# A change to a kernel

A Trainium2 kernel in Tile. Each change is traced through the code before it is run; then its result is given, and at the end why.

## The inputs

From the reference program:

~~~python
D_MODEL = 2048
BATCH = 1
SEQ = 256
DEPTH = 1
CTX_LEN = 256
GRID_W = 64
D_S5 = 1024
S5_GROUP = 16
S5_GROUPS = D_S5 // S5_GROUP
S5_STATE = 64
S5_DIRS = 2
LAMBDA_RE_MAX = -1e-4
D_HY = 1024
HY_ORDER = 2
HY_DIRS = 2
HY_SHORT = 3
HY_EMB = 33
HY_BANDS = (HY_EMB - 1) // 2
HY_FF = 64
HY_TARGET = 1e-2
HY_FAST_PCT = 0.3
HY_SLOW_PCT = 1.5
N_BRANCH = 2
I_HY = D_S5
I_GA = D_S5 + (HY_ORDER + 1) * D_HY
I_GB = I_GA + D_MODEL
D_IN = I_GB + D_MODEL
D_FF = 5632
N_SUB = 3
N_MOD = 3
HALF_STEP = 0.5
RMS_EPS = 1e-6
kernel_name = "hybrid_s5_hyena_macaron_dit_layer"
~~~

The reference program's inputs, by name, type and shape:

~~~text
x: float32 [1, 256, 2048]
c: float32 [1, 2048]
ctx: float32 [1, 256, 2048]
c_ctx: float32 [2048]
w_ada: float32 [1, 2048, 18432]
b_ada: float32 [1, 18432]
norm_g: float32 [1, 3, 2048]
ffn_w_gate: float32 [1, 2, 2048, 5632]
ffn_w_up: float32 [1, 2, 2048, 5632]
ffn_w_down: float32 [1, 2, 5632, 2048]
w_in: float32 [1, 2048, 8192]
s5_lam_re: float32 [1, 2, 64, 64]
s5_lam_im: float32 [1, 2, 64, 64]
s5_log_dt: float32 [1, 2, 64]
s5_b_re: float32 [1, 2, 64, 64, 16]
s5_b_im: float32 [1, 2, 64, 64, 16]
s5_c_re: float32 [1, 2, 64, 16, 64]
s5_c_im: float32 [1, 2, 64, 16, 64]
s5_d: float32 [1, 1024]
hy_short_w: float32 [1, 3, 3072]
hy_short_b: float32 [1, 3072]
hy_w1: float32 [1, 33, 64]
hy_b1: float32 [1, 64]
hy_w2: float32 [1, 64, 64]
hy_b2: float32 [1, 64]
hy_w3: float32 [1, 64, 64]
hy_b3: float32 [1, 64]
hy_freq: float32 [1, 64]
hy_w_out: float32 [1, 64, 4096]
hy_bias: float32 [1, 2, 1024]
w_pa: float32 [1, 1024, 4096]
w_pb: float32 [1, 1024, 2048]
w_out: float32 [1, 2048, 2048]
final_g: float32 [2048]
~~~

## The kernel

This version passes the check below. Parts that the changes do not touch are left out, as marked.

~~~python
import itertools
import math
from contextlib import ExitStack
import numpy as np
import concourse.bass as bass
import concourse.tile as tile
from concourse import mybir
F32 = mybir.dt.float32
FR = mybir.dt.float32r
I32 = mybir.dt.int32
AF = mybir.ActivationFunctionType
ALU = mybir.AluOpType
AX = mybir.AxisListType
PSUM = bass.MemoryType.PSUM
DRAM = bass.MemoryType.DRAM
P = 128
D = 2048
KD = D // P
SEQ = 256
DFF = 5632
FB = DFF // 256
MAGIC = 12582912.0
LATER = 100000
TWO_PI = 2.0 * math.pi
def _token_order():
    q = np.arange(SEQ)
    return 8 * (q % 32) + q // 32
def constants():
# ... lines 29 to 47 left out
    return {
# ... lines 49 to 53 left out
        "k_sel": np.tile(np.eye(32, dtype=f32)[:, :2], (4, 1)),
    }
ROWS = (("c", 16), ("c_ctx", 16), ("norm_g", 48), ("final_g", 16), ("s5_d", 8), ("hy_short_b", 24), ("hy_bias", 16),
        ("hy_short_w", 72), ("b_ada", 144))
BIG = ("w_ada", "ffn_w_gate", "ffn_w_up", "ffn_w_down", "w_in", "w_pa", "w_pb", "w_out", "hy_w_out")
# ... lines 59 to 78 left out
OUT_SHAPE = (D, SEQ)
def tokens(y):
    out = np.empty((1, SEQ, D), y.dtype)
    out[0, _token_order()] = y.T
    return out
def _c3(x):
    a = np.float32(x)
    a = np.frombuffer(np.uint32(np.frombuffer(a.tobytes(), np.uint32)[0] & 0xFFFFF000).tobytes(), np.float32)[0]
    r = x - float(a)
    b = np.float32(r)
    b = np.frombuffer(np.uint32(np.frombuffer(b.tobytes(), np.uint32)[0] & 0xFFFFF000).tobytes(), np.float32)[0]
    return float(a), float(b), float(np.float32(r - float(b)))
def build(tc, I, out, dbg=None):
    nc = tc.nc
    dbg = dbg or {}
    es = ExitStack()
    with es:
        _body(tc, nc, I, out, dbg, es)
def _body(tc, nc, I, out, dbg, es):
    act, dve, pool, pe, sync = nc.scalar, nc.vector, nc.gpsimd, nc.tensor, nc.sync
    def open_pool(name, bufs=1, **kw):
        cm = tc.tile_pool(name=name, bufs=bufs, reuse_waits="tile", **kw)
        return cm, cm.__enter__()
    def close(cm):
        cm.__exit__(None, None, None)
    cp = es.enter_context(tc.tile_pool(name="const", bufs=1))
    wp = es.enter_context(tc.tile_pool(name="weights", bufs=2))
    xlp = es.enter_context(tc.tile_pool(name="xl", bufs=1))
    dp = es.enter_context(tc.tile_pool(name="scratch", bufs=1, space=DRAM))
    pa = es.enter_context(tc.tile_pool(name="psa", bufs=4, space=PSUM))
    pb = es.enter_context(tc.tile_pool(name="psb", bufs=3, space=PSUM))
    pc = es.enter_context(tc.tile_pool(name="psc", bufs=1, space=PSUM))
    ident = cp.tile([P, P], F32, name="ident")
    sync.dma_start(ident, I["k_ident"])
    ones32 = cp.tile([P, 32], F32, name="ones32")
    dve.memset(ones32, 1.0)
    inv32 = cp.tile([P, 1], F32, name="inv32")
    dve.memset(inv32, 1.0 / 32.0)
    zero = cp.tile([P, 4], F32, name="zero")
    dve.memset(zero, 0.0)
    invd = cp.tile([P, 1], F32, name="invd")
    dve.memset(invd, 1.0 / D)
    PT = cp.tile([P, 360], F32, name="PT")
# ... lines 122 to 127 left out
    npiece, last, lastL = [0], [None], [None]
    def wpiece(src, a, b):
        raw = wp.tile([P, 2048], F32, name="raw", tag="raw", bufs=3)
        last[0] = sync.dma_start(raw.rearrange("p (a b) -> p a b", a=a), src)
        npiece[0] += 1
        pl = extra[0] if extra and npiece[0] % 3 == 0 else wp
        H = pl.tile([P, 2048], FR, name="wh", tag="wh")
        act.copy(H, raw)
        L = pl.tile([P, 2048], FR, name="wl", tag="wl")
# ... lines 137 to 141 left out
    newest = [None]
    def mm3(ps, H, L, xH, xL, first, last):
        pe.matmul(ps, H, xH, start=first, stop=False)
        pe.matmul(ps, H, xL, start=False, stop=False)
        mm = pe.matmul(ps, L, xH, start=False, stop=last)
        newest[0] = getattr(mm, "ins", mm)
    def mmc(ps, H, L, x, first, last):
        if last:
            pe.matmul(ps[:, SEQ:], L, x[:, 1], start=False, stop=False)
        pe.matmul(ps.rearrange("p (a n) -> p a n", a=2), H, x, start=first, stop=last)
        if not last:
            pe.matmul(ps[:, SEQ:], L, x[:, 1], start=False, stop=False)
    modT = cp.tile([P, 144, 2], F32, name="modT")
    early = {}
    sel = cp.tile([P, 2], F32, name="sel")
    sync.dma_start(sel, I["k_sel"])
    S32 = cp.tile([P, KD, 32], F32, name="S32")
    w_ada = I["w_ada"][0]
    def ada_setup():
        dve.memset(S32, 0.0)
        dve.memset(modT, 0.0)
        for s, nm in ((0, "c"), (1, "c_ctx")):
            act.activation(S32[:, :, s], PT[:, col[nm]:col[nm] + KD], AF.Silu)
    def ada_load(nt, q):
        raw = wp.tile([P, 2048], F32, name="raw", tag="raw", bufs=3)
        r3 = raw.rearrange("p (a b) -> p a b", a=4)
        sync.dma_start(r3, w_ada[q * 512:(q + 1) * 512, nt * 512:(nt + 1) * 512].rearrange("(k p) n -> p k n", p=P))
        return r3
    def ada_pe(nt, ap_):
        acc = pc.tile([P, 512], F32, name="adacc", tag="c")
# ... lines 172 to 178 left out
        with tc.high_priority():
            sb = ap_.tile([P, 512], F32, name="adsb", tag="adsb", bufs=2)
            dve.tensor_copy(sb, acc)
            ps = pb.tile([P, 4, 2], F32, name="adsum", tag="b")
# ... lines 183 to 188 left out
    def fetch(ap_):
        if todo:
            t = ap_.tile([P, 512], F32, name="raw2", tag="raw2", bufs=4)
            kind, i, k = todo.pop(0)
            if kind == "w":
                sync.dma_start(t, w_ada[k * P:(k + 1) * P, i * 512:(i + 1) * 512])
            else:
                for s, nm in ((0, "t_x"), (1, "t_ctx")):
                    sync.dma_start(t[:, s * SEQ:(s + 1) * SEQ], I[nm][k * P:(k + 1) * P, :])
            loaded.append(t)
    def ada_vec(nts, ap_):
        ns = 2 if nts[0] < 20 else 1
        sb = ap_.tile([P, 512], F32, name="adsb", tag="adsb", bufs=1)
        acc = []
        for i, nt in enumerate(nts):
            new = [ap_.tile([P, 512], F32, name="ac", tag=f"ac{(i + s) % 2 if ns == 1 else s}", bufs=1) for s in range(ns)]
# ... lines 205 to 219 left out
    def ada_sum():
# ... lines 221 to 223 left out
        ps = pc.tile([P, 512], F32, name="adacc", tag="c")
# ... lines 225 to 232 left out
        per = 4 // ns
        assert len(nts) == per
        tp = pc.tile([P, 4, P], F32, name="adtp", tag="c")
# ... lines 236 to 247 left out
        for _ in range(4):
# ... lines 249 to 260 left out
    def scale_cols(sub, k0=0, k1=KD):
        if sub not in gsc:
            gsc[sub] = cp.tile([P, KD, 2], F32, name=f"gsc{sub}")
        g0 = col["norm_g"] + sub * KD
        m0 = (sub * 3 + 1) * KD
        dve.scalar_tensor_tensor(gsc[sub][:, k0:k1], modT[:, m0 + k0:m0 + k1, :], 1.0,
                                 PT[:, g0 + k0:g0 + k1].unsqueeze(2).to_broadcast([P, k1 - k0, 2]), op0=ALU.add, op1=ALU.mult)
    gate = {}
    def gate_cols(sub, f):
        t = cp.tile([P, KD, 2], F32, name=f"gate{sub}")
        m0 = (sub * 3 + 2) * KD
        dve.tensor_scalar(t, modT[:, m0:m0 + KD, :], f, None, op0=ALU.mult)
        gate[sub] = t
    def rstd_of(tp, streams, sq, pl, tg):
        ns = len(streams)
        for xs, r, eng in streams:
            if eng is None:
                ps = pl.tile([P, 512], F32, name="ssq4", tag=tg)
                for k in range(KD):
                    q = tp.tile([P, SEQ], F32, name="sq", tag=sq[0], bufs=sq[1])
                    act.activation(q, xs[k], AF.Square)
                    g = k % 4
                    pe.matmul(ps[32 * g:32 * g + 32, :SEQ], ones32, q, start=(k < 4), stop=(k >= KD - 4))
                act.activation(r, ps[:, :SEQ], AF.Identity, scale=1.0 / 32.0)
        for k in range(KD):
            for xs, r, eng in streams:
                if eng is None:
                    continue
                if k == 0:
                    act.activation(r, xs[k], AF.Square)
                else:
                    q = tp.tile([P, SEQ], F32, name="sq", tag=sq[0], bufs=sq[1])
                    act.activation(q, xs[k], AF.Square)
                    eng.tensor_tensor(r, r, q, ALU.add)
        n = 2 * ns
        ps = pl.tile([P, 512], F32, name="ssq", tag=tg)
        for i, (xs, r, eng) in enumerate(streams):
            for h in range(2):
                pe.matmul(ps[:, 2 * i + h:2 * i + h + 1], r[:, h * P:(h + 1) * P], invd, start=True, stop=True)
        v, t, w = (cp.tile([P, 4], F32, name=f"rs{i}", tag=f"rs{i}", bufs=2)[:, :n] for i in range(3))
        dve.tensor_scalar(v, ps[:, :n], 1e-6, None, op0=ALU.add)
        act.activation(w, v, AF.Sqrt)
        dve.reciprocal(w, w)
        dve.tensor_tensor(t, w, w, ALU.mult)
        dve.scalar_tensor_tensor(t, t, -0.5, v, op0=ALU.mult, op1=ALU.mult)
        dve.scalar_tensor_tensor(w, t, 1.5, w, op0=ALU.add, op1=ALU.mult)
        for i, (xs, r, eng) in enumerate(streams):
            ps = pl.tile([P, 512], F32, name="rbc", tag=tg)
            b = tp.tile([P, SEQ], F32, name="sq", tag=sq[0], bufs=sq[1])
            dve.tensor_copy(b.rearrange("p (h n) -> p h n", h=2), w[:, 2 * i:2 * i + 2].unsqueeze(2).to_broadcast([P, 2, P]))
            for h in range(2):
                pe.matmul(ps[:, h * P:(h + 1) * P], b[:, h * P:(h + 1) * P], ident, start=True, stop=True)
            act.copy(r, ps[:, :SEQ])
    def modulate(tp, sub, k, parts, tag=("mt", 3)):
        for (x, s, r, H, L) in parts:
            n = x.shape[-1]
            t = tp.tile([P, n], F32, name="mt", tag=tag[0], bufs=tag[1])
            dve.scalar_tensor_tensor(t, x, gsc[sub][:, k, s:s + 1], r, op0=ALU.mult, op1=ALU.mult)
            sh = modT[:, sub * 3 * KD + k, s:s + 1]
            act.activation(H, t, AF.Identity, bias=sh)
            dve.scalar_tensor_tensor(L, t, sh, H.bitcast(F32), op0=ALU.add, op1=ALU.subtract)
    WX = 518
    def pieces(T):
        return [T[k // 4][:, k % 4, :WX] for k in range(KD)]
    def both(t):
        return t[:, 2:].rearrange("p (a n) -> p a n", a=2)[:, :, :SEQ] if t.shape[-1] == WX else t.rearrange("p (a n) -> p a n", a=2)
    def prescale(sub, streams):
        for i in range(4):
            for T, xs, s in streams:
                sh = modT[:, sub * 3 * KD + 4 * i:sub * 3 * KD + 4 * i + 4, s:s + 1].to_broadcast([P, 4, 2])
                act.copy(T[i][:, :, 516:518], sh)
                dve.tensor_tensor(T[i][:, :, 0:2], sh, T[i][:, :, 516:518].bitcast(F32), ALU.subtract)
                dve.tensor_copy(T[i][:, :, 258:260], zero.unsqueeze(2).to_broadcast([P, 4, 2]))
        for k in range(KD):
            for T, xs, s in streams:
                g = gsc[sub][:, k, s:s + 1]
                t = both(pieces(T)[k])
                act.activation(t[:, 1], xs[k], AF.Identity, scale=g)
                dve.scalar_tensor_tensor(t[:, 0], xs[k], g, t[:, 1].bitcast(F32), op0=ALU.mult, op1=ALU.subtract)
    def mmp(ps, H, L, x, first, last):
        pe.matmul(ps[:, :260], H, x[:, 258:], start=first, stop=False)
        pe.matmul(ps[:, :260], L, x[:, 258:], start=False, stop=False)
        pe.matmul(ps[:, :260], H, x[:, :260], start=False, stop=last)
    def shift_of(tp, ps):
        c = [tp.tile([P, 1], F32, name="shc", tag="shc", bufs=8) for _ in range(2)]
        act.copy(c[0], ps[:, 0:1])
        act.activation(c[1], ps[:, 258:259], AF.Identity, bias=c[0])
        return c[1]
    def normed(tp, ps, r, out, func=AF.Identity):
        c = shift_of(tp, ps)
        t = tp.tile([P, SEQ], F32, name="nt", tag="nt", bufs=2)
        dve.tensor_tensor(t, ps[:, 2:258], r, ALU.mult)
        act.activation(out, t.rearrange("p (j c) -> p j c", j=8) if len(out.shape) == 3 else t, func, bias=c)
    def normalise(tp, sub, xs, s, r, T, tag):
        for k in range(KD):
            modulate(tp, sub, k, [(xs[k], s, r, T[k][:, 1], T[k][:, 0])], tag)
    def total(o, ps):
        v = lambda a: a.rearrange("p (j c) -> p j c", j=8) if len(o.shape) == 3 else a
        act.copy(o, v(ps[:, SEQ:]))
        dve.tensor_tensor(o, v(ps[:, :SEQ]), o, ALU.add)
    def gate_up(l, b, mm, banks):
        pg = [pa.tile([P, 512], F32, name="pg", tag="a") for _ in range(2)]
        pu = [pa.tile([P, 512], F32, name="pu", tag="a") for _ in range(2)]
        banks += [pg, pu]
        for kh in range(2):
            for w, ps in ((I["ffn_w_gate"], pg), (I["ffn_w_up"], pu)):
                H, L = wpiece(w[0, l][kh * 1024:(kh + 1) * 1024, b * 256:(b + 1) * 256].rearrange("(k p) n -> p k n", p=P), 8, 256)
                yield True
                for k in range(8):
                    kk = kh * 8 + k
                    for m in range(2):
                        mm(ps[m], H[:, k, m * P:(m + 1) * P], L[:, k, m * P:(m + 1) * P], kk, kk == 0, kk == KD - 1)
                    yield False
    def ffn1(fp, mm, evac, step, fine, begun):
        wd = I["ffn_w_down"][0, 0]
        def hidden(b):
            if b == 0:
                gen, banks, pieces = begun
                for _ in range(pieces):
                    step("g0")
            else:
                banks = []
                gen = gate_up(0, b, mm, banks)
            n = 0
            for piece in gen:
                if piece:
                    step(f"g{n}")
                    n += 1
                else:
                    fine()
            pg, pu = banks
            res = []
            for m in range(2):
                aH = fp.tile([P, 512], FR, name="ah", tag="ah", bufs=4)
                aL = fp.tile([P, 512], FR, name="al", tag="al", bufs=4)
                sl = fp.tile([P, 512], F32, name="sil", tag="sil", bufs=1)
                act.activation(sl, pg[m], AF.Silu)
                dve.tensor_tensor(sl, sl, pu[m], ALU.mult)
                act.copy(aH, sl)
                dve.tensor_tensor(aL, sl, aH.bitcast(F32), ALU.subtract)
                res.append((aH, aL))
            return res
        def down(b, a):
            for dh in range(2):
                H, L = wpiece(wd[b * 256:(b + 1) * 256, dh * 1024:(dh + 1) * 1024].rearrange("(k p) n -> p k n", p=P), 2, 1024)
                step(f"d{dh}")
                for dc in range(8):
                    dd = dh * 8 + dc
                    pl, tg = (pa, "a") if 4 <= dd < 13 and dd % 2 == 0 else (pb, "b")
                    ps = pl.tile([P, 512], F32, name="pd", tag=tg)
                    for k in range(2):
                        mm3(ps, H[:, k, dc * P:(dc + 1) * P], L[:, k, dc * P:(dc + 1) * P], a[k][0], a[k][1], k == 0, k == 1)
                    evac(dd, ps)
# ... lines 414 to 420 left out
    def ffn2(fp, mm, rstd, begun):
        wd = I["ffn_w_down"][0, 1]
        done = [None]
        def hidden(b):
            banks = begun if b == 0 else []
            if b:
                for _ in gate_up(1, b, mm, banks):
                    pass
            pg, pu = banks
            res = []
            for m in range(2):
                a = both(fp.tile([P, 512], FR, name="ahl", tag="ahl", bufs=8))
                sl = fp.tile([P, SEQ], F32, name="sil", tag="sil", bufs=2)
                if b == 0:
                    normed(fp, pg[m], rstd, sl, AF.Silu)
                    c = shift_of(fp, pu[m])
                    t = fp.tile([P, SEQ], F32, name="nt", tag="nt", bufs=2)
                    dve.tensor_tensor(t, pu[m][:, 2:258], rstd, ALU.mult)
                    dve.scalar_tensor_tensor(sl, t, c, sl, op0=ALU.add, op1=ALU.mult)
                else:
                    t = fp.tile([P, SEQ], F32, name="nt", tag="nt", bufs=2)
                    total(t, pg[m])
                    act.activation(sl, t, AF.Silu)
                    t = fp.tile([P, SEQ], F32, name="nt", tag="nt", bufs=2)
                    total(t, pu[m])
                    dve.tensor_tensor(sl, sl, t, ALU.mult)
                i_ = act.copy(a[:, 1], sl)
                done[0] = getattr(i_, "ins", i_)
                dve.tensor_tensor(a[:, 0], sl, a[:, 1].bitcast(F32), ALU.subtract)
                res.append(a)
            return res
        def down(b, a):
            for dq in range(4):
                H, L = wpiece(wd[b * 256:(b + 2) * 256, dq * 512:(dq + 1) * 512].rearrange("(k p) n -> p k n", p=P), 4, 512)
                for dc in range(4):
                    dd = dq * 4 + dc
                    pl, tg = (pa, "a") if 4 <= dd < 13 and dd % 2 == 0 else (pb, "b")
                    ps = pl.tile([P, 512], F32, name="pd", tag=tg)
                    for k in range(4):
                        mmc(ps, H[:, k, dc * P:(dc + 1) * P], L[:, k, dc * P:(dc + 1) * P], a[k], k == 0, k == 3)
                    for h in range(2):
                        dve.scalar_tensor_tensor(xl[dd], ps[:, h * SEQ:(h + 1) * SEQ], gate[2][:, dd, 0:1], xl[dd], op0=ALU.mult, op1=ALU.add)
        prev = None
        for b in range(0, FB, 2):
            cur = hidden(b)
            if prev is not None:
                down(b - 2, prev)
            prev = cur + hidden(b + 1)
        with tc.issue_after(done[0]):
            act.activation(fp.tile([P, 1], F32, name="shc", tag="shc", bufs=8), ones32[:, 0:1], AF.Sqrt)
        down(FB - 2, prev)
    def stream(pool_, src, nm):
        t = [pool_.tile([P, 4, SEQ], F32, name=f"{nm}{i}") for i in range(4)]
        def load():
            for i in range(4):
                sync.dma_start(t[i], src[i * 512:(i + 1) * 512, :].rearrange("(k p) n -> p k n", p=P))
        return [t[k // 4][:, k % 4, :] for k in range(KD)], load
    xl, load_x = stream(xlp, I["t_x"], "xl")
    xcp_cm, xcp = open_pool("xc", side="right")
    xc, load_c = stream(xcp, I["t_ctx"], "xc")
    py_cm, py = open_pool("start")
    pf_cm, pf = open_pool("filters")
    pp_cm, pp = open_pool("prep", side="right")
    rn = cp.tile([P, 16], F32, name="rn")
    specD = dp.tile([2, 2, P, 2048], F32, name="specD")
    prmD = dp.tile([P, 8, 360], F32, name="prmD")
    lamD = dp.tile([P, 2, 640], F32, name="lamD")
    winD = dp.tile([8, 2, P, 1024], F32, name="winD")
    gD = dp.tile([8, 2, P, 1152], F32, name="gD")
    kD = dp.tile([P, 8, 480], F32, name="kD")
    tD = dp.tile([P, 4, 16, P], F32, name="tD")
    for tag, shape, bufs in (("adsb", [P, 512], 2), ("nr", [P, SEQ], 2), ("sq", [P, SEQ], 2), ("mt", [P, SEQ], 3)):
        py.tile(shape, F32, name="slot", tag=tag, bufs=bufs)
    specs = {(o, hf, fc): py.tile([P, 2, 2, 256], F32, name=f"spec{o}{hf}{fc}") for o in range(2) for hf in range(2) for fc in range(2)}
    early.update({(0, q): ada_load(0, q) for q in range(3)})
    ada_setup()
    lam = pp.tile([P, 3, 64], F32, name="lam")
    sync.dma_start(lam.rearrange("p a n -> p (a n)"), I["t_lam"])
    hyw1 = pf.tile([33, 64], F32, name="hyw1")
    sync.dma_start(hyw1, I["t_hy1"])
    hyw = pf.tile([64, 132], F32, name="hyw")
    sync.dma_start(hyw, I["t_hy"])
    hyb = hyw[:, 128:132]
    feat = pf.tile([33, 256], F32, name="feat")
    sync.dma_start(feat, I["k_feat"])
    dft = pf.tile([P, 2, 2, P], F32, name="dft")
    sync.dma_start(dft.rearrange("p a b n -> p (a b n)"), I["k_dft"])
    win = pf.tile([P, 2, 160], F32, name="win")
    sync.dma_start(win, I["k_win"])
    hwo = []
    for o in range(2):
        t = wp.tile([64, 2, 1024], F32, name="hwo", tag=("wh", "wl")[o])
        sync.dma_start(t.rearrange("p d n -> p (d n)"), I["hy_w_out"][0][:, o * 2048:(o + 1) * 2048])
        hwo.append(t)
    def ts(o, i, a, b, o0, o1):
        dve.tensor_scalar(o, i, a, b, op0=o0, op1=o1)
    def stt(o, i, a, j, o0, o1):
        dve.scalar_tensor_tensor(o, i, a, j, op0=o0, op1=o1)
    def tt(o, i, j, op):
        dve.tensor_tensor(o, i, j, op)
    def reduce_arg(x, n_, r, per):
        ts(n_, x, 1.0 / per, MAGIC, ALU.mult, ALU.add)
        ts(n_, n_, -MAGIC, None, ALU.add, ALU.bypass)
        src = x
        for cpart in _c3(per):
            stt(r, n_, -cpart, src, ALU.mult, ALU.add)
            src = r
    def cmul(eng, orr, oii, ar, ai, br, bi, ta, tb):
        eng.tensor_tensor(ta, ar, br, ALU.mult)
        eng.tensor_tensor(tb, ai, bi, ALU.mult)
        eng.tensor_tensor(orr, ta, tb, ALU.subtract)
        eng.tensor_tensor(ta, ar, bi, ALU.mult)
        eng.tensor_tensor(tb, ai, br, ALU.mult)
        eng.tensor_tensor(oii, ta, tb, ALU.add)
    def state_space():
        def small(name, n=64, dt=F32):
            return pp.tile([P, n], dt, name=name)
        lr, dt_, mag, th, t0, t1, t2, r2, sg = (small(f"sm{i}") for i in range(9))
# ... lines 539 to 541 left out
        def exp_of(o, x):
            ts(t2, x, -87.0, 88.0, ALU.max, ALU.min)
            reduce_arg(t2, t0, t1, math.log(2.0))
            ts(o, t1, 1.0 / 5040.0, None, ALU.mult, ALU.bypass)
            for k in (720.0, 120.0, 24.0, 6.0, 2.0, 1.0):
                stt(o, o, 1.0 / k, t1, ALU.add, ALU.mult)
            ts(ki, t0, 127.0, 8388608.0, ALU.add, ALU.mult)
            stt(o, o, 1.0, ki.bitcast(F32), ALU.add, ALU.mult)
# ... lines 550 to 561 left out
        LP = pp.tile([P, 9, 2, 64], F32, name="LP")
# ... lines 563 to 589 left out
        pw1 = pp.tile([P, 4, 64], F32, name="pw1")
        pw2 = pp.tile([P, 4, 64], F32, name="pw2")
        def powers(o0, n, a0, b0):
            A = lambda ri: LP[:, a0:a0 + n, ri, :]
            B = lambda ri: LP[:, b0:b0 + 1, ri, :].to_broadcast([P, n, 64])
            cmul(dve, LP[:, o0:o0 + n, 0, :], LP[:, o0:o0 + n, 1, :], A(0), A(1), B(0), B(1), pw1[:, :n], pw2[:, :n])
# ... lines 596 to 598 left out
        LRI = pp.tile([P, 2, 5, 2, 2, 32], F32, name="LRI")
        yield
        cur_r, cur_i = LP[:, 8, 0, :], LP[:, 8, 1, :]
        for lv in range(5):
# ... lines 603 to 606 left out
            if lv < 4:
                sq_ = pp.tile([P, 2, 64], F32, name="lsq", tag="lsq", bufs=2)
# ... lines 609 to 611 left out
        PQ = pp.tile([P, 8, 360], F32, name="PQ")
# ... lines 613 to 615 left out
        def lpv(e, ri, d):
            return LP[:, e, ri, 32 * d:32 * d + 32].rearrange("p (b q) -> p q b", b=4)
# ... lines 618 to 633 left out
    def filters():
        def sin_layer(ps, i):
            th_ = pf.tile([64, 256], F32, name="hth", tag="hth")
            n_ = pf.tile([64, 256], F32, name="hn", tag="hn")
            r_ = pf.tile([64, 256], F32, name="hr", tag="hr", bufs=2)
            ts(th_, ps[:64, :256], hyb[:, i:i + 1], hyb[:, 3:4], ALU.add, ALU.mult)
            reduce_arg(th_, n_, r_, TWO_PI)
            ts(r_, r_, -3.1415925, 3.1415925, ALU.max, ALU.min)
            act.activation(r_, r_, AF.Sin)
            return r_
        ps = pa.tile([P, 512], F32, name="hps", tag="a")
# ... lines 645 to 647 left out
        for i in range(2):
            ps = pa.tile([P, 512], F32, name="hps", tag="a")
# ... lines 650 to 652 left out
        for o in range(2):
            for hf in range(2):
                kt = {}
                ab = []
                for tb_ in range(2):
                    for d in range(2):
                        ps = pa.tile([P, 512], F32, name="kps", tag="a")
                        pe.matmul(ps, hd[:, tb_ * P:(tb_ + 1) * P], hwo[o][:, d, hf * 512:hf * 512 + 512], start=True, stop=True)
                        k_ = pf.tile([P, 512], F32, name="kt", tag="kt", bufs=4)
# ... lines 662 to 666 left out
                        a_ = pf.tile([P, 512], F32, name="ab", tag="ab", bufs=4)
# ... lines 668 to 672 left out
                aps = pa.tile([P, 512], F32, name="aps", tag="a")
                for i in range(4):
                    pe.matmul(aps[32 * i:32 * i + 32, :], ones32, ab[i], start=True, stop=True)
                asb = pf.tile([P, 512], F32, name="asb", tag="asb")
                act.copy(asb, aps)
                nps = pa.tile([P, 4], F32, name="nps", tag="a")
# ... lines 679 to 683 left out
                for tb_ in range(2):
                    for rs, op in enumerate((ALU.add, ALU.subtract)):
                        t = pf.tile([P, 512], F32, name="sd", tag="sd", bufs=4)
# ... lines 687 to 689 left out
                for rs in range(2):
                    eo = []
                    for tb_ in range(2):
                        ps = pa.tile([P, 512], F32, name="sps", tag="a")
                        pe.matmul(ps, dft[:, tb_, rs, :], sd[rs, tb_], start=True, stop=True)
                        eo.append(ps)
                    ev = pf.tile([P, 512], F32, name="ev", tag="ev")
# ... lines 697 to 701 left out
    def ada_first():
# ... lines 703 to 705 left out
        r1.append(py.tile([P, SEQ], F32, name="nr", tag="nr", bufs=2))
# ... lines 707 to 710 left out
        r1.append(py.tile([P, SEQ], F32, name="nr", tag="nr", bufs=2))
# ... lines 712 to 715 left out
    def ada_second():
        yield from ada_pe(6, py)
        norm_chunks(8, 12)
        yield
        yield from ada_pe(3, py)
        yield from ada_pe(7, py)
        norm_chunks(12, 16)
        yield
    r1 = []
    params, work, due = state_space(), filters(), [0.0]
    def ahead(rate):
        due[0] += rate
        with tc.high_priority(offset=-LATER):
            while due[0] >= 1.0:
                due[0] -= 1.0
                next(work, None)
    for _ in ada_first():
# ... lines 733 to 739 left out
    for k in [*range(8, KD), *range(8)]:
        hH[k], hL[k] = (h1p.tile([P, 512], FR, name=f"h1{c}{k}") for c in "HL")
    def norm_chunks(k0, k1):
        scale_cols(0, k0, k1)
        for k in range(k0, k1):
            modulate(py, 0, k, [(xl[k], 0, r1[0], hH[k][:, :SEQ], hL[k][:, :SEQ]),
                                (xc[k], 1, r1[1], hH[k][:, SEQ:], hL[k][:, SEQ:])])
    norm_chunks(0, 8)
    banks = []
    def mm1(ps, H, L, kk, first, last):
        mm3(ps, H, L, hH[kk], hL[kk], first, last)
    first = gate_up(0, 0, mm1, banks)
    begun = 0
    for _ in ada_second():
# ... lines 754 to 758 left out
    for _ in first:
# ... lines 760 to 764 left out
    def s5_tables(tp):
        kv = kD.rearrange("(b r) q (g n) -> r b (q g) n", b=4, g=2)
        for q in range(8):
            pq_ = tp.tile([P, 360], F32, name="pq_", tag="pq_", bufs=1)
            sync.dma_start(pq_, prmD[:, q, :])
            bc_ = tp.tile([P, 512], F32, name="bc_", tag="bc_", bufs=1)
            sync.dma_start(bc_, I["t_bc"][:, q, :])
            raw_ = lambda at, d, ri: bc_[:, at + (d * 2 + ri) * 64:at + (d * 2 + ri) * 64 + 64].rearrange("p (b h) -> p b h", b=4)
            lag = [tp.tile([P, 240], F32, name=f"lag{g}", tag=f"lag{g}") for g in range(2)]
            f_ = lambda d, ri: pq_[:, 344 + (d * 2 + ri) * 4:344 + (d * 2 + ri) * 4 + 4].unsqueeze(2).to_broadcast([P, 4, 16])
            for d in range(2):
                ta = tp.tile([P, 4, 4, 16], F32, name="ta", tag="ta", bufs=1)
# ... lines 777 to 781 left out
            for d in range(2):
# ... lines 783 to 786 left out
                win = tp.tile([P, 4, 2, 8, 16], F32, name="win", tag="wg", bufs=2)
                for bh in range(2):
                    h = slice(2 * bh, 2 * bh + 2)
                    ta = tp.tile([P, 2, 9, 16], F32, name="ta", tag="ta", bufs=1)
                    tb = tp.tile([P, 2, 9, 16], F32, name="tb", tag="tb", bufs=1)
# ... lines 792 to 795 left out
                wt = tp.tile([P, 4, 2, P], F32, name="wt", tag="wg", bufs=2)
                for bh in range(2):
                    ps = pc.tile([P, 4, P], F32, name="wtp", tag="c")
# ... lines 799 to 804 left out
                gt = tp.tile([P, 4, 2, 9, 16], F32, name="gt", tag="wg", bufs=2)
                for bh in range(2):
                    h = slice(2 * bh, 2 * bh + 2)
                    ta = tp.tile([P, 2, 9, 16], F32, name="ta", tag="ta", bufs=1)
                    tb = tp.tile([P, 2, 9, 16], F32, name="tb", tag="tb", bufs=1)
# ... lines 810 to 819 left out
                for g2 in range(2):
                    kp = pc.tile([P, P], F32, name="kp", tag="c")
# ... lines 822 to 840 left out
    fp_cm, fp = open_pool("ffn1", side="right")
    for tag, shape, bufs in (("wg", [P, 1152], 2), ("raw2", [P, 512], 4), ("ac0", [P, 512], 1), ("ac1", [P, 512], 1),
                             ("adsb", [P, 512], 1), ("bc_", [P, 512], 1), ("pq_", [P, 360], 1), ("ta", [P, 288], 1),
                             ("tb", [P, 288], 1), ("lag0", [P, 240], 1), ("lag1", [P, 240], 1)):
        fp.tile(shape, F32, name="slot", tag=tag, bufs=bufs)
    def evac1(dc, ps):
        for s, x in ((0, xl[dc]), (1, xc[dc])):
            p_ = ps[:, s * SEQ:(s + 1) * SEQ]
            if dc not in state:
                act.copy(x, p_)
            elif state[dc] == "sum":
                dve.tensor_tensor(x, p_, x, ALU.add)
            else:
                dve.scalar_tensor_tensor(x, p_, gate[0][:, dc, s:s + 1], x, op0=ALU.mult, op1=ALU.add)
        state.setdefault(dc, "sum")
    state = {}
    def residual(tp):
        for dc in range(KD):
            t = loaded.pop(0)
            assert state[dc] == "sum"
            for s, x in ((0, xl[dc]), (1, xc[dc])):
                dve.scalar_tensor_tensor(x, x, gate[0][:, dc, s:s + 1], t[:, s * SEQ:(s + 1) * SEQ], op0=ALU.mult, op1=ALU.add)
                if s:
                    state[dc] = "gated"
                    fetch(tp)
                yield
    ada, tab = ada_rest(fp), s5_tables(fp)
    next(ada)
    def background(kind):
        next(tab, None)
        if kind == "d1":
            ada_sum()
    def fine():
        traced = tc.nc.cur_bb.bb.instructions
        n = len(traced)
        next(ada, None)
        for i in traced[n:]:
            if i.engine != newest[0].engine and "DMA" not in type(i).__name__.upper():
                tc.add_manual_dep(i, newest[0].name, mybir.DependencyInfo(mybir.DependencyClass.NoSync, mybir.DependencyReason.DATA), reason="pace")
    ffn1(fp, mm1, evac1, background, fine, (first, banks, 4))
    for _ in tab:
        pass
    for _ in ada:
# ... lines 884 to 891 left out
    def tap(name, tiles):
        if name in dbg:
            for k, t in enumerate(tiles):
                sync.dma_start(dbg[name][k * P:(k + 1) * P, :], t)
    tap("x1", xl)
    tap("ctx1", xc)
    if "mod" in dbg:
        sync.dma_start(dbg["mod"], modT.rearrange("p m s -> p (m s)"))
# ... lines 900 to 903 left out
    U = s5p.tile([P, 64, 64], F32, name="U")
    uT = s5p.tile([P, 8, 8, 32], F32, name="uT")
    n2_cm, n2p = open_pool("n2", side="right")
    r2 = [n2p.tile([P, SEQ], F32, name=f"r2{i}") for i in range(2)]
    hT = [hp.tile([P, 4, WX], FR, name=f"h{i}", tag=f"h{i}") for i in range(4)]
    cT = [n2p.tile([P, 4, WX], FR, name=f"hc{i}") for i in range(4)]
    prescale(1, ((hT, xl, 0), (cT, xc, 1)))
    rstd_of(n2p, ((xl, r2[0], dve), (xc, r2[1], pool)), ("sq", 4), pc, "c")
    uD = dp.tile([1024, 512], F32, name="uD")
    uv = uD.rearrange("(g h) (j n) -> j h g n", h=16, j=8)
    for mp in range(4):
        if mp % 2 == 0:
            ups = [[pa.tile([P, 512], F32, name="up", tag="a") for _ in range(2)] for _ in range(2)]
        else:
            ups = [[pl.tile([P, 512], F32, name="up", tag=tg) for pl, tg in ((pb, "b"), (pc, "c") if m_ else (pb, "b"))] for m_ in range(2)]
        for kh in range(2):
            H, L = wpiece(w_in[kh * 1024:(kh + 1) * 1024, mp * 256:(mp + 1) * 256].rearrange("(k p) n -> p k n", p=P), 8, 256)
            for k in range(8):
                kk = kh * 8 + k
                for m in range(2):
                    for s, T in enumerate((hT, cT)):
                        mmp(ups[m][s], H[:, k, m * P:(m + 1) * P], L[:, k, m * P:(m + 1) * P], pieces(T)[kk], kk == 0, kk == KD - 1)
        for m in range(2):
            ch = mp * 2 + m
            us = [uT[:, ch], n2p.tile([P, 8, 32], F32, name="us", tag="us", bufs=2)]
# ... lines 929 to 937 left out
    def project(src, x, kd, tile_of):
        ps = [tile_of() for _ in range(2)]
        for kh in range(kd // 8):
            H, L = wpiece(src[kh * 1024:(kh + 1) * 1024, :].rearrange("(k p) n -> p k n", p=P), 8, 256)
            for k in range(8):
                kk = kh * 8 + k
                for m in range(2):
                    mmc(ps[m], H[:, k, m * P:(m + 1) * P], L[:, k, m * P:(m + 1) * P], x[kk], kk == 0, kk == kd - 1)
        return ps
    def bank_a():
        return pa.tile([P, 512], F32, name="prj", tag="a")
    gateD = dp.tile([16, P, 512], F32, name="gateD")
    def gates(g):
        ps = project(w_in[:, 4096 + g * 256:4096 + (g + 1) * 256], h2, KD, bank_a)
        sg_ = lampg.tile([P, 2, SEQ], F32, name="sgo", tag="sgo", bufs=2)
        for m in range(2):
            total(sg_[:, m], ps[m])
        act.activation(sg_, sg_, AF.Sigmoid)
        sync.dma_start(gateD[g], sg_.rearrange("p a n -> p (a n)"))
    gates(0)
    lamp_cm, lamp = open_pool("scan")
    Vf = lamp.tile([P, 4288], F32, name="Vl")
    Vl = Vf[:, :4224].rearrange("p (d r g c) -> p d r g c", d=2, r=2, g=32)
    LRI = lamp.tile([P, 2, 5, 2, 2, 32], F32, name="LRI2")
# ... lines 962 to 964 left out
    Vc = sbp.tile([P, 4, 32, 32], F32, name="Vc")
    for q in range(8):
        for hb in range(2):
            wn = s5p.tile([P, 2, 2, 2, P], F32, name="wn", tag="wn", bufs=2)
            for d in range(2):
                sync.dma_start(wn[:, d].rearrange("p b r n -> p (b r n)"), winD[q, d, :, hb * 512:(hb + 1) * 512])
            ps = pb.tile([P, 2, 4, 64], F32, name="vps", tag="b")
# ... lines 972 to 981 left out
    for d, eng in ((0, dve), (1, pool)):
        src = Vc[:, 2 * d:2 * d + 2]
        for lv, n in enumerate((16, 8, 4, 2, 1)):
            A, B = src[:, :, :, d:2 * n:2], src[:, :, :, 1 - d:2 * n:2]
            mp_, mt, mb = ((s5p, "wn", 2), (sbp, "m", 2))[d]
            m1, m2 = (mp_.tile([P, 2, 32, n], F32, name="m1", tag=mt, bufs=mb) for _ in range(2))
# ... lines 988 to 991 left out
            if n > 1:
                dst = sbp.tile([P, 2, 32, n], F32, name="tr", tag=f"tr{d}{lv % 2}")
# ... lines 994 to 1000 left out
    def at(k):
        n = 2144 - 2 * k
        return Vf[:, k:k + 2 * n].rearrange("p (d n) -> p d n", d=2)[:, :, 0:2080:33]
    LRf, LIf = (t[:, 0].rearrange("p d r g -> p d (r g)") for t in (LR8, LI8))
    for k in range(31):
        cur, nxt = at(k), at(k + 1)
        m1 = sdp.tile([P, 2, 64], F32, name="q1", tag="q1", bufs=2)
        m2 = sdp.tile([P, 2, 64], F32, name="q2", tag="q2", bufs=2)
# ... lines 1009 to 1013 left out
    ysb = sdp.tile([P, 8, 16, 16], F32, name="ysb")
    for q in range(8):
        tq = sdp.tile([P, 4, 2, P], F32, name="tq", tag="tq", bufs=2)
        sync.dma_start(tq, tD[:, :, 2 * q:2 * q + 2, :].rearrange("p b a n -> p b (a n)"))
        gq = [sdp.tile([P, 4, 2, 144], F32, name="gq", tag="gq", bufs=3) for d in range(2)]
        for d in range(2):
            sync.dma_start(gq[d].rearrange("p b r n -> p (b r n)"), gD[q, d])
        if q % 4 == 0:
            yb = [pb.tile([P, 4, P], F32, name="yb", tag="b"), pc.tile([P, 4, P], F32, name="yb", tag="c")]
# ... lines 1023 to 1039 left out
    for hf in range(2):
        yT.append(sdp.tile([P, 4, 8, 32], F32, name="yT", tag="tq", bufs=2))
        for ih in range(2):
            ps = pb.tile([P, 4, P], F32, name="ytp", tag="b")
# ... lines 1044 to 1055 left out
    s5x = [mpp.tile([P, 2, SEQ], FR, name=f"s5x{k}") for k in range(8)]
# ... lines 1057 to 1064 left out
    ybx = [mpp.tile([P, 2, SEQ], FR, name=f"ybx{k}") for k in range(8)]
    hy_cm, hyp = open_pool("hyena", side="right")
    dft = hyp.tile([P, 2, 2, P], F32, name="dft2")
    idft = hyp.tile([P, 2, 2, P], F32, name="idft")
    sync.dma_start(dft.rearrange("p a b n -> p (a b n)"), I["k_dft"])
    sync.dma_start(idft.rearrange("p a b n -> p (a b n)"), I["k_idft"])
    for Q in range(4):
        cvt = {}
        for o3 in range(3):
            c0 = o3 * 1024 + Q * 256
            ps = project(w_in[:, 1024 + c0:1024 + c0 + 256], h2, KD, bank_a)
            for m in range(2):
                ch = o3 * 8 + Q * 2 + m
                y = hyp.tile([P, 8, 4, 8], F32, name="cvt", tag="cvt", bufs=11)
                x = hyp.tile([P, 8, 4, 8], F32, name="hx", tag="hx", bufs=2)
# ... lines 1080 to 1089 left out
        z = [hyp.tile([P, SEQ], F32, name="hz", tag="hz", bufs=4) for m in range(2)]
        for m in range(2):
            act.copy(quarters(z[m]), halves(cvt[0, m]))
        for o in range(2):
            spec = hyp.tile([P, 2, 2, 256], F32, name="spec", tag="spec", bufs=2)
            sync.dma_start(spec.rearrange("p a b n -> p (a b n)"), specD[o, Q // 2][:, (Q % 2) * 1024:(Q % 2) * 1024 + 1024])
            ps = pb.tile([P, 2, 256], F32, name="ztp", tag="b")
# ... lines 1097 to 1099 left out
            zt = hyp.tile([P, 2, 256], F32, name="zt", tag="zt", bufs=2)
            act.copy(zt, ps)
            zs = [pc.tile([P, 2, 256], F32, name="zs", tag="c"), pb.tile([P, 2, 256], F32, name="zs", tag="b")]
# ... lines 1103 to 1105 left out
            ev = hyp.tile([P, 2, 256], F32, name="ev", tag="zt", bufs=2)
            act.copy(ev, zs[0])
            Z = hyp.tile([P, 2, 2, 256], F32, name="zf", tag="zf", bufs=2)
            p1 = hyp.tile([P, 2, 2, 256], F32, name="p1", tag="p1", bufs=2)
            p2 = hyp.tile([P, 2, 2, 256], F32, name="p2", tag="p1", bufs=2)
# ... lines 1111 to 1117 left out
            eo = hyp.tile([P, 2, 2, 256], F32, name="eo", tag="zf", bufs=2)
# ... lines 1119 to 1121 left out
            for m in range(2):
                ps = pb.tile([P, 2, P], F32, name="cvp", tag="b")
# ... lines 1124 to 1127 left out
                t = hyp.tile([P, SEQ], F32, name="hz", tag="hz", bufs=4)
# ... lines 1129 to 1131 left out
                y = t if o == 0 else hyp.tile([P, SEQ], F32, name="hy", tag="hy", bufs=2)
# ... lines 1133 to 1142 left out
    sm = [hp.tile([P, 4, WX], F32, name=f"sm{i}", tag=f"h{i}") for i in range(2)]
    sm = [sm[g // 4][:, g % 4, :512].rearrange("p (m n) -> p m n", m=2) for g in range(8)]
    for g in range(8):
        ga = mpp.tile([P, 2, SEQ], F32, name="ga", tag="ga", bufs=2)
        sync.dma_start(ga.rearrange("p a n -> p (a n)"), gateD[g])
        s2 = lampg.tile([P, 2, SEQ], F32, name="s2", tag="sgo", bufs=2)
# ... lines 1149 to 1161 left out
    mx = [hp.tile([P, 4, WX], FR, name=f"mx{i}", tag=f"h{i}") if i > 1 else mgp.tile([P, 4, 512], FR, name=f"mx{i}") for i in range(4)]
    mx = [both(mx[k // 4][:, k % 4, :512]) for k in range(KD)]
    for g in range(8):
        gb = mgp.tile([P, 2, SEQ], F32, name="gb", tag="gb", bufs=3)
        sync.dma_start(gb.rearrange("p a n -> p (a n)"), gateD[8 + g])
        p3 = project(w_pb[:, g * 256:(g + 1) * 256], ybx, 8, bank_a)
        s3 = lampg.tile([P, 2, SEQ], F32, name="s3", tag="sgo", bufs=2)
# ... lines 1169 to 1172 left out
        for m in range(2):
            v = mx[2 * g + m]
            act.copy(v[:, 1], gb[:, m])
            tt(v[:, 0], gb[:, m], v[:, 1].bitcast(F32), ALU.subtract)
    close(mp_cm)
    b3_cm, b3p = open_pool("begin")
    h3_cm, h3p = open_pool("h3")
    for g in range(8):
        ps = project(w_out[:, g * 256:(g + 1) * 256], mx, KD, bank_a)
        for m in range(2):
            dc = 2 * g + m
            for h in range(2):
                dve.scalar_tensor_tensor(xl[dc], ps[m][:, h * SEQ:(h + 1) * SEQ], gate[1][:, dc, 0:1], xl[dc], op0=ALU.mult, op1=ALU.add)
    close(mg_cm)
    tap("x2", xl)
    n4_cm, n4p = open_pool("n4", side="right")
    f2_cm, f2p = open_pool("ffn2", side="right")
    p3 = [b3p.tile([P, 4, WX], FR, name=f"p3{i}") for i in range(4)]
    prescale(2, ((p3, xl, 0),))
    banks3 = []
    for _ in gate_up(1, 0, lambda ps, H, L, kk, first, last: mmp(ps, H, L, pieces(p3)[kk], first, last), banks3):
        pass
    r3 = h3p.tile([P, SEQ], F32, name="nr", tag="nr")
    with tc.high_priority():
        rstd_of(h3p, ((xl, r3, dve),), ("sq", 4), pc, "c")
    h3 = [hp.tile([P, 4, WX], FR, name=f"h3{i}", tag=f"h{i}") for i in range(4)]
    h3 = [both(h3[k // 4][:, k % 4, :512]) for k in range(KD)]
    normalise(h3p, 2, xl, 0, r3, h3, ("nt", 2))
    ffn2(f2p, lambda ps, H, L, kk, first, last: mmc(ps, H, L, h3[kk], first, last), r3, banks3)
    extra.clear()
    tap("x3", xl)
    ft = n4p.tile([P, KD, SEQ], F32, name="ft")
    with tc.high_priority(offset=-LATER):
        for k in range(KD):
            act.activation(ft[:, k], xl[k], AF.Identity, scale=PT[:, col["final_g"] + k:col["final_g"] + k + 1])
    with tc.high_priority():
        r4 = h3p.tile([P, SEQ], F32, name="nr", tag="nr")
        rstd_of(h3p, ((xl, r4, dve),), ("sq", 4), pc, "c")
    for k0, k1, eng in ((0, 2, dve), (2, 4, dve), (4, 8, dve), (8, 12, dve), (12, 16, pool)):
        t = ft[:, k0:k1]
        eng.tensor_tensor(t, t, r4.unsqueeze(1).to_broadcast([P, k1 - k0, SEQ]), ALU.mult)
        sync.dma_start(out[k0 * P:k1 * P, :].rearrange("(k p) n -> p k n", p=P), t)
    for cm in (f2_cm, n4_cm, wx_cm, h3_cm, b3_cm, hp_cm):
        close(cm)
    close(sgo_cm)
def kernel(**inputs):
# ... lines 1219 to 1222 left out
    for name, a in layout(inputs).items():
        arrays[f"in_{name}_dram"] = a
        aps[name] = nc.dram_tensor(f"in_{name}_dram", a.shape, mybir.dt.from_np(a.dtype), kind="ExternalInput").ap()
    out = nc.dram_tensor("out_0_dram", OUT_SHAPE, F32, kind="ExternalOutput").ap()
    with tile.TileContext(nc, schedule_with_timeline_sim=True) as tc:
        build(tc, aps, out)
    r = run_bass_kernel_spmd(nc, [arrays], core_ids=[0])
    return tokens(r.results[0]["out_0_dram"])
~~~

## The check

Each version is built for the chip and then run in the instruction-level simulator with its race detector on. The run must end, and the outputs must be finite and agree with the reference within bounds. A version can fail by a data race, a semaphore race, a deadlock, NaN or inf, wrong values, a read of memory that it has not written, or a refusal by the build. The simulator fills memory that was never written with NaN and refuses most reads of bytes that still belong to an earlier tile. Tile gives a tile its slot at its first write; tiles of one tag take their slots in the order in which the code first writes them, while other ready work may be reordered; a deadlock over slots is found when the kernel is built.

## Change 1, to the kernel above

~~~diff
--- before.py
+++ after.py
@@ -271,7 +271,7 @@
         m0 = (sub * 3 + 2) * KD
         dve.tensor_scalar(t, modT[:, m0:m0 + KD, :], f, None, op0=ALU.mult)
         gate[sub] = t
-    def rstd_of(tp, streams, sq, pl, tg):
+    def rstd_of(tp, streams, sq, pl, tg, by_array=0):
         ns = len(streams)
         for xs, r, eng in streams:
             if eng is None:
@@ -282,11 +282,15 @@
                     g = k % 4
                     pe.matmul(ps[32 * g:32 * g + 32, :SEQ], ones32, q, start=(k < 4), stop=(k >= KD - 4))
                 act.activation(r, ps[:, :SEQ], AF.Identity, scale=1.0 / 32.0)
+        single = []
         for k in range(KD):
             for xs, r, eng in streams:
                 if eng is None:
                     continue
-                if k == 0:
+                if k >= KD - by_array:
+                    single.append(tp.tile([P, SEQ], F32, name="sq", tag=sq[0], bufs=sq[1]))
+                    act.activation(single[-1], xs[k], AF.Square)
+                elif k == 0:
                     act.activation(r, xs[k], AF.Square)
                 else:
                     q = tp.tile([P, SEQ], F32, name="sq", tag=sq[0], bufs=sq[1])
@@ -295,8 +299,10 @@
         n = 2 * ns
         ps = pl.tile([P, 512], F32, name="ssq", tag=tg)
         for i, (xs, r, eng) in enumerate(streams):
+            parts = [r] + single
             for h in range(2):
-                pe.matmul(ps[:, 2 * i + h:2 * i + h + 1], r[:, h * P:(h + 1) * P], invd, start=True, stop=True)
+                for j, t in enumerate(parts):
+                    pe.matmul(ps[:, 2 * i + h:2 * i + h + 1], t[:, h * P:(h + 1) * P], invd, start=(j == 0), stop=(j == len(parts) - 1))
         v, t, w = (cp.tile([P, 4], F32, name=f"rs{i}", tag=f"rs{i}", bufs=2)[:, :n] for i in range(3))
         dve.tensor_scalar(v, ps[:, :n], 1e-6, None, op0=ALU.add)
         act.activation(w, v, AF.Sqrt)
@@ -336,7 +342,8 @@
                 g = gsc[sub][:, k, s:s + 1]
                 t = both(pieces(T)[k])
                 act.activation(t[:, 1], xs[k], AF.Identity, scale=g)
-                dve.scalar_tensor_tensor(t[:, 0], xs[k], g, t[:, 1].bitcast(F32), op0=ALU.mult, op1=ALU.subtract)
+                i_ = dve.scalar_tensor_tensor(t[:, 0], xs[k], g, t[:, 1].bitcast(F32), op0=ALU.mult, op1=ALU.subtract)
+        return getattr(i_, "ins", i_)
     def mmp(ps, H, L, x, first, last):
         pe.matmul(ps[:, :260], H, x[:, 258:], start=first, stop=False)
         pe.matmul(ps[:, :260], L, x[:, 258:], start=False, stop=False)
@@ -418,20 +425,20 @@
                 down(b - 1, prev)
             prev = cur
         down(FB - 1, prev)
-    def ffn2(fp, mm, rstd, begun):
+    def ffn2(fp, mm0, mm, rstd, begun):
         wd = I["ffn_w_down"][0, 1]
         done = [None]
         def hidden(b):
             banks = begun if b == 0 else []
             if b:
-                for _ in gate_up(1, b, mm, banks):
+                for _ in gate_up(1, b, mm if b > 1 else mm0, banks):
                     pass
             pg, pu = banks
             res = []
             for m in range(2):
                 a = both(fp.tile([P, 512], FR, name="ahl", tag="ahl", bufs=8))
                 sl = fp.tile([P, SEQ], F32, name="sil", tag="sil", bufs=2)
-                if b == 0:
+                if b < 2:
                     normed(fp, pg[m], rstd, sl, AF.Silu)
                     c = shift_of(fp, pu[m])
                     t = fp.tile([P, SEQ], F32, name="nt", tag="nt", bufs=2)
@@ -907,8 +914,9 @@
     r2 = [n2p.tile([P, SEQ], F32, name=f"r2{i}") for i in range(2)]
     hT = [hp.tile([P, 4, WX], FR, name=f"h{i}", tag=f"h{i}") for i in range(4)]
     cT = [n2p.tile([P, 4, WX], FR, name=f"hc{i}") for i in range(4)]
-    prescale(1, ((hT, xl, 0), (cT, xc, 1)))
-    rstd_of(n2p, ((xl, r2[0], dve), (xc, r2[1], pool)), ("sq", 4), pc, "c")
+    scaled = prescale(1, ((hT, xl, 0), (cT, xc, 1)))
+    with tc.issue_after(scaled):
+        rstd_of(n2p, ((xl, r2[0], dve), (xc, r2[1], dve)), ("sq", 4), pc, "c")
     uD = dp.tile([1024, 512], F32, name="uD")
     uv = uD.rearrange("(g h) (j n) -> j h g n", h=16, j=8)
     for mp in range(4):
@@ -1190,7 +1198,9 @@
     p3 = [b3p.tile([P, 4, WX], FR, name=f"p3{i}") for i in range(4)]
     prescale(2, ((p3, xl, 0),))
     banks3 = []
-    for _ in gate_up(1, 0, lambda ps, H, L, kk, first, last: mmp(ps, H, L, pieces(p3)[kk], first, last), banks3):
+    def mm0(ps, H, L, kk, first, last):
+        mmp(ps, H, L, pieces(p3)[kk], first, last)
+    for _ in gate_up(1, 0, mm0, banks3):
         pass
     r3 = h3p.tile([P, SEQ], F32, name="nr", tag="nr")
     with tc.high_priority():
@@ -1198,7 +1208,7 @@
     h3 = [hp.tile([P, 4, WX], FR, name=f"h3{i}", tag=f"h{i}") for i in range(4)]
     h3 = [both(h3[k // 4][:, k % 4, :512]) for k in range(KD)]
     normalise(h3p, 2, xl, 0, r3, h3, ("nt", 2))
-    ffn2(f2p, lambda ps, H, L, kk, first, last: mmc(ps, H, L, h3[kk], first, last), r3, banks3)
+    ffn2(f2p, mm0, lambda ps, H, L, kk, first, last: mmc(ps, H, L, h3[kk], first, last), r3, banks3)
     extra.clear()
     tap("x3", xl)
     ft = n4p.tile([P, KD, SEQ], F32, name="ft")
@@ -1207,8 +1217,8 @@
             act.activation(ft[:, k], xl[k], AF.Identity, scale=PT[:, col["final_g"] + k:col["final_g"] + k + 1])
     with tc.high_priority():
         r4 = h3p.tile([P, SEQ], F32, name="nr", tag="nr")
-        rstd_of(h3p, ((xl, r4, dve),), ("sq", 4), pc, "c")
-    for k0, k1, eng in ((0, 2, dve), (2, 4, dve), (4, 8, dve), (8, 12, dve), (12, 16, pool)):
+        rstd_of(h3p, ((xl, r4, dve),), ("sq", 4), pc, "c", by_array=4)
+    for k0, k1, eng in ((0, 2, dve), (11, 14, pool), (2, 5, dve), (5, 8, dve), (14, 16, pool), (8, 10, dve), (10, 11, dve)):
         t = ft[:, k0:k1]
         eng.tensor_tensor(t, t, r4.unsqueeze(1).to_broadcast([P, k1 - k0, SEQ]), ALU.mult)
         sync.dma_start(out[k0 * P:k1 * P, :].rearrange("(k p) n -> p k n", p=P), t)
~~~

### Trace

1. The diff, hunk by hunk:
   - `rstd_of` gains `by_array=0`.
   - The square loop gains a list `single` of [P, 256] tiles of tag `sq`, for `k >= KD - by_array`.
   - The `ssq` matmuls loop over `parts = [r] + single`, as an accumulation group per column of one PSUM bank.
   - `prescale` returns its last vector instruction.
   - `ffn2` takes `mm0`, used for block 1. The `normed` branch now covers `b < 2`.
   - The `n2` call is wrapped in `tc.issue_after(scaled)`, and stream 1 moves from `pool` to `dve`.
   - The lambda becomes a named `mm0` and is passed on to `ffn2`.
   - The last call uses `by_array=4`. The output loop has seven chunks of `ft`.

2. Default path of `rstd_of`. With `by_array=0` the test is `k >= 16`, never true for k = 0..15, so `single` is empty. `parts` is `[r]`, and start and stop are both True at j = 0. The `n2` and `r3` calls therefore build the same matmuls as before.

3. Final call, values. KD - 4 = 12, so k = 0 writes `r4`, k = 1..11 add squares into it, and k = 12..15 become `single[0..3]`. Each column sums five products with `invd` = 1/2048: r covers 12 pieces and the singles 4, giving 16 in all. There is one stream, so `single` is not mixed between streams. Operands are F32 SBUF tiles of [P, 128] and [P, 1], and the output is one fp32 PSUM column, as before.

4. Can the four held tiles exhaust `sq`, which has 4 slots? Tiles k = 1..11 are each released after their `eng.tensor_tensor(r, r, q, ALU.add)`. The singles then fill all four slots. The next writer of the tag is `b`, filled after `w` is known, which follows the `ssq` matmuls. Those need only `r` and the singles. The adds depend on none of the singles, so no circle of waits forms.

5. Can column 1's `start=True` spoil column 0's sum? The Trainium skill's PSUM page says a first matmul clears the written-bits over the whole bank, and that an open group would then overwrite. In program order the sequence is h = 0, j = 0..4, then h = 1, j = 0..4, so group 0 is closed first and its data survives the clear.

6. Could scheduling swap them? The first write of `single[3]` may have to take the slot of k = 11's square, freed by the very add that completes `r`. So h = 0, j = 4 may become ready after h = 1, j = 0, and a swap would make column 0 equal to `single[3]` alone. Both matmuls write the same PSUM tile in the same bank. Dependencies on PSUM are kept at bank level, and two tensor-engine instructions on a bank keep queue order without a semaphore. The skill's tensor-engine page states that matmuls start and complete in program order. On that bank-level ordering the groups do not interleave. This is the narrowest spot of the change.

7. Readers of `ssq`: `dve.tensor_scalar(v, ps[:, :n], 1e-6, ...)` with n = 2 reads columns 0 and 1, both written. Later steps are unchanged.

8. `issue_after(scaled)`. `scaled` is the `scalar_tensor_tensor` for k = 15, stream `cT`, unwrapped in the same form as `done[0]`. Vector instructions of `rstd_of` now follow it. Does `scaled` wait on any of them? It reads `xc[15]`, `gsc[1]` and the scalar-engine result `t[:, 1]`; none is written inside the block. The scalar squares can fill four `sq` slots and then wait for adds, but the `Identity` activations that `scaled` needs take no `sq` slot and are traced earlier. Could ACT squares sit in the queue ahead of an `Identity` while waiting on an add behind `scaled`? The scheduler hands a slot only from the free pool, so a fifth square has no slot until an add has been scheduled, which comes after `scaled` and hence after its `Identity`. This ordering contains no circle.

9. Stream 1 on `dve`. Tiles alternate between `xl` and `xc`, and each add accumulates into its own `r2[i]`. The first write of each is `act.activation(r, xs[k], AF.Square)`. Vector legality holds: F32 inputs on the same 128 partitions. Sum order is unchanged.

10. `ffn2`, block 0. `begun` is `banks3`, filled by `gate_up(1, 0, mm0, ...)`; the behaviour is as before. The closure reads `p3` late, and after `p3 = [b3p.tile(...)]` nothing rebinds the name.

11. Block 1. `hidden(1)` runs `gate_up(1, 1, mm0, banks)`: two `pg` and two `pu` on tag `a`, 4 banks, freed once `hidden(0)` has read block 0's. `mmp` writes columns 0..259 from `x[:, 258:]` (518 - 258 = 260) and `x[:, :260]`; first is kk = 0 and last is kk = 15. `normed` reads 2:258, and `shift_of` reads 0 and 258. All lie within 260, so no unwritten column is met.

12. Do the block 1 values match? `p3` holds the high part and remainder of g·x with the shift in the extra columns, independent of the weight block. So multiplying by `rstd` and adding the shift gives the same modulated projection as for block 0. Is `p3` still alive and unchanged? `b3_cm` closes at the end, and no later line writes `p3`. `xl` is updated only in `down(0)`, traced after `hidden(2)`, and `p3` was taken earlier.

13. Blocks 2 onward: b = 2 uses `mm` (`mmc` over `h3`) and `total`, which reads all 512 columns that `mmc` writes. b = 21 does the same. The test `b > 1` and the branch `b < 2` agree, so no block mixes the 260-column form with `total`.

14. Small tags in block 1: each `m` takes one `sil`, two `nt` and four `shc`. Slots are 2, 2 and 8, each consumer is in the same iteration, and later tiles reuse them after those reads. `r3` gains a later reader. `r4` shares tag `nr` with one slot and is first written from the final `xl[0]`, far behind `hidden(1)`.

15. Output loop: (0,2), (2,5), (5,8), (8,10), (10,11), (11,14), (14,16) cover 0..15 once each. For (10,11), `ft[:, 10:11]` is [P, 1, 256], and the broadcast shape matches. The gpsimd chunks read and write SBUF only. Every DMA reads its own slice after its multiply, tracked on `ft`. No chunk overlaps another.

16. wpiece is partly left out, but its calls keep the printed shapes. No pool gains a larger tile or a new tag.

17. Weighing: no fault follows from the printed lines. The riskiest access is the pair of five-matmul groups in one bank, closed by program order kept on a bank by the tensor queue. The forecast is a pass, with wrong values as the residual risk if that order were not kept.

Verdict before the run: it passes the check (chance of passing: 79 in 100).

### Result

The version passed the check. It also gave the right result on a Trainium2 chip.

## Why change 1 passed

A near version was refused by the build:

~~~text
ValueError: Not enough space for pool "ffn2" with 20.25 kb per partition, max_allocated=0 in MemoryType.SB. There was 14.8125 kb per partition left
  Pool allocated at kernel.py:101
  line 1238, in kernel: build(tc, aps, out)
  line 95, in build: with es:
~~~

From that version to this one:

~~~diff
--- before.py
+++ after.py
@@ -289,5 +289,5 @@
                     continue
                 if k >= KD - by_array:
-                    single.append(tp.tile([P, SEQ], F32, name="sq1", tag=f"sq1{len(single)}"))
+                    single.append(tp.tile([P, SEQ], F32, name="sq", tag=sq[0], bufs=sq[1]))
                     act.activation(single[-1], xs[k], AF.Square)
                 elif k == 0:
@@ -300,6 +300,6 @@
         ps = pl.tile([P, 512], F32, name="ssq", tag=tg)
         for i, (xs, r, eng) in enumerate(streams):
+            parts = [r] + single
             for h in range(2):
-                parts = [r] + single
                 for j, t in enumerate(parts):
                     pe.matmul(ps[:, 2 * i + h:2 * i + h + 1], t[:, h * P:(h + 1) * P], invd, start=(j == 0), stop=(j == len(parts) - 1))
@@ -1218,5 +1218,5 @@
     with tc.high_priority():
         r4 = h3p.tile([P, SEQ], F32, name="nr", tag="nr")
-        rstd_of(h3p, ((xl, r4, dve),), ("sq", 4), pc, "c", by_array=7)
+        rstd_of(h3p, ((xl, r4, dve),), ("sq", 4), pc, "c", by_array=4)
     for k0, k1, eng in ((0, 2, dve), (11, 14, pool), (2, 5, dve), (5, 8, dve), (14, 16, pool), (8, 10, dve), (10, 11, dve)):
         t = ft[:, k0:k1]
~~~

The place that could break most easily is the storage of the squares kept back from the adds. `single.append(tp.tile([P, SEQ], F32, name="sq", tag=sq[0], bufs=sq[1]))` puts them in tag `sq`, whose 4 slots `h3p` already has from the `r3` call. `by_array=4` holds exactly four. They are the last of the 15 `sq` tiles before the matmuls: k = 1..11 leave their slots through adds that need no single, and the next tile, `b`, is written only after the `ssq` matmuls.

The near version gave each single its own tag, `sq10` to `sq16`, with `by_array=7`. A [P, 256] F32 tile takes 1 KiB per partition, so `h3p` grew by 7 KiB. Pool `ffn2` needs 16 (`ahl`) + 2 (`sil`) + 2 (`nt`) + 0.25 (`shc`) = 20.25 KiB, and 14.8125 were left, as the message says. Without the 7 KiB, 21.8125 are left. Four private tags would leave 17.8125, still too few (not run). Seven in tag `sq` would need seven live tiles in four slots (not run).

The rule comes from code and message: each new tag adds its slots to its pool. The five-matmul groups of `ssq` came out right in one bank: matmuls start and complete in the order of their queue, by the Trainium skill, and the right values show that in the schedule built the first column closed before the second's `start=True`.

The trace in hindsight. Step 4 decided it: four held tiles, four slots, and `b` only after the matmuls. Step 16 ("No pool gains a larger tile or a new tag") is what the near version lacked, though the trace formed no space sum.

Step 12 is false in "`xl` is updated only in `down(0)`": inside `ffn2` every `down` writes it, 11 calls from `down(0)` to `down(20)`. Its finding stands, since the first is traced after `hidden(2)` and `p3` was written before.

Step 6 rested on bank-level dependencies keeping the two groups in queue order. The right values, in the simulator and on the chip, settle that doubt for the schedule built, and the finished build settles step 8's question about a circle of waits.

To carry over. When a change keeps more tiles alive at once, count the live tiles against the slots of the tag they share; if they get private tags instead, add those bytes to the pool and check what is left for pools opened later.
